# A change to a kernel

A Trainium2 kernel in raw Bass. Each change is traced through the code before it is run; then its result is given, and at the end why.

## The inputs

From the reference program:

~~~python
D_MODEL = 1024
BATCH = 1
SEQ = 512
DEPTH = 2
EPS = 1e-6
RWKV_HEADS = 8
RWKV_HEAD_DIM = 64
RWKV_DIM = RWKV_HEADS * RWKV_HEAD_DIM
DECAY_LORA = 64
AAA_LORA = 64
GATE_LORA = 160
RWKV_IN = 3 * RWKV_DIM + DECAY_LORA + AAA_LORA + GATE_LORA
GN_EPS = 64e-5
MLA_HEADS = 4
MLA_NOPE = 64
MLA_ROPE = 32
MLA_QK = MLA_NOPE + MLA_ROPE
MLA_V = 64
MLA_DIM = MLA_HEADS * MLA_V
Q_LORA = 192
KV_LORA = 128
MLA_IN = Q_LORA + KV_LORA + MLA_ROPE
ROPE_THETA = 10000.0
Q_BLOCK = 128
GMLP_GROUPS = 4
GMLP_GROUP_DIM = 64
GMLP_DIM = GMLP_GROUPS * GMLP_GROUP_DIM
CHUNK = 128
GMLP_IN = 2 * GMLP_DIM
N_IN = RWKV_IN + MLA_IN + GMLP_IN
D_MIX = RWKV_DIM + MLA_DIM + GMLP_DIM
MEM_TOKENS = 256
MEM_HEADS = 4
MEM_HEAD_DIM = 64
MEM_DIM = MEM_HEADS * MEM_HEAD_DIM
N_GROUPS = 4
EXPERTS_PER_GROUP = 8
N_EXPERTS = N_GROUPS * EXPERTS_PER_GROUP
TOP_K = 2
D_EXPERT = 512
MOE_BLOCK = 128
kernel_name = 'hybrid_rwkv7_mla_gmlp_memxattn_hmoe'
~~~

The reference program's inputs, by name, type and shape:

~~~text
x: float32 [1, 512, 1024]
mem: float32 [1, 256, 1024]
positions: int32 [1, 512]
norm_mix_g: float32 [2, 1024]
w_in: float32 [2, 1024, 2688]
shift_mu: float32 [2, 1824]
rwkv_w0: float32 [2, 512]
rwkv_w_up: float32 [2, 64, 512]
rwkv_a0: float32 [2, 512]
rwkv_a_up: float32 [2, 64, 512]
rwkv_g_up: float32 [2, 160, 512]
rwkv_k_k: float32 [2, 512]
rwkv_k_a: float32 [2, 512]
rwkv_r_k: float32 [2, 8, 64]
rwkv_ln_g: float32 [2, 512]
rwkv_ln_b: float32 [2, 512]
mla_q_norm_g: float32 [2, 192]
mla_w_uq: float32 [2, 192, 384]
mla_kv_norm_g: float32 [2, 128]
mla_w_ukv: float32 [2, 128, 512]
mla_q_g: float32 [2, 96]
mla_k_g: float32 [2, 96]
gmlp_v_norm_g: float32 [2, 256]
gmlp_ws: float32 [2, 4, 128, 128]
gmlp_b: float32 [2, 4, 128]
w_out: float32 [2, 1024, 1024]
mem_norm_g: float32 [1024]
mem_w_kv: float32 [1024, 512]
mem_k_g: float32 [64]
norm_mem_g: float32 [2, 1024]
mem_w_q: float32 [2, 1024, 256]
mem_q_g: float32 [2, 64]
mem_w_o: float32 [2, 256, 1024]
norm_ffn_g: float32 [2, 1024]
moe_w_group: float32 [2, 1024, 4]
moe_b_group: float32 [2, 4]
moe_w_expert: float32 [2, 1024, 32]
moe_b_expert: float32 [2, 32]
moe_w1: float32 [2, 32, 1024, 512]
moe_w3: float32 [2, 32, 1024, 512]
moe_w2: float32 [2, 32, 512, 1024]
~~~

## The kernel

This version passes the check below. Parts that the changes do not touch are left out, as marked.

~~~python
import numpy as np
import concourse.bass as bass
from concourse import mybir
from contextlib import ExitStack
F32 = mybir.dt.float32
I32 = mybir.dt.int32
ALU = mybir.AluOpType
ACT = mybir.ActivationFunctionType
AX = mybir.AxisListType.X
P = 128
DEPTH, SEQ, D = 2, 512, 1024
NT = SEQ // P
KD = D // P
# ... lines 14 to 17 left out
QK, NOPE, HALF = 96, 64, 16
NG, NE, EPG = 4, 32, 8
DE = 512
HM = DE // P
CAP = 64
# ... lines 23 to 34 left out
COLS = {}
# ... lines 36 to 39 left out
    COLS[_name] = _at
    _at += _n
NCOL = _at
class Chain:
    def __init__(self, sem):
        self.sem, self.n = sem, 0
    def on(self, eng):
        def step(ins):
            self.n += 1
            ins.then_inc(self.sem, 1)
            eng.wait_ge(self.sem, self.n)
        return step
def build(nc, xT_d, memT_d, pos_d, inv_d, colp_d, memcol_d, w_in_d, lora_d, gup_d, gup2_d, wuq_d, wukv_d, wsT_d,
          gb_d, w_out_d, wkv_d, wm_d, wr_d, br_d, we_d, out_d):
    ctx = ExitStack()
    with ctx:
# ... lines 56 to 60 left out
        def sem(name):
            stage.append(held[0].enter_context(nc.semaphore(name)))
            return stage[-1]
        def clear(some):
            nums = sorted(x.num for x in some)
            first = nums[0]
            for a, b in zip(nums, nums[1:] + [None]):
                if b != a + 1:
                    nc.sync.sem_clear(range(first, a + 1))
                    first = b
        def end_stage():
            clear(stage)
            nc.all_engine_barrier()
            held[0].close()
            stage.clear()
            held[0] = ExitStack()
# ... lines 77 to 81 left out
        def layer_sem(name):
            layer_sems.append(ctx.enter_context(nc.semaphore(name)))
            return layer_sems[-1]
        B = [ctx.enter_context(nc.psum_tensor(f"bank{i}", [P, 512], F32)) for i in range(8)]
        xT = sb("xT", [P, KD, SEQ])
        hT = sb("hT", [P, KD, SEQ])
        ring = sb("ring", [P, 6, 4096])
        arena = sb("arena", [P, 10880])
        ident = sb("ident", [P, P])
# ... lines 91 to 94 left out
        before = sb("before", [P, P])
# ... lines 96 to 105 left out
        epsc = sb("epsc", [P, 6])
        colp = sb("colp", [P, NCOL])
# ... lines 108 to 113 left out
        wr = sb("wr", [P, KD, NG + NE])
        brb = sb("brb", [P, NG + NE])
# ... lines 116 to 120 left out
        small = sb("small", [P, 640])
# ... lines 122 to 137 left out
        def col(name, i=0):
            return colp[:, COLS[name] + i:COLS[name] + i + 1]
        def keep_busy(bank, n, w):
            for _ in range(n):
                nc.tensor.matmul(bank[:, 0:w], ident[:, :], mask4[:, 0:w // P, :], start=True, stop=True)
# ... lines 143 to 149 stand in the diff
        s_e = [layer_sem(f"expert_weights{u}") for u in range(6)]
        ring_flat = ring[:, :, :].rearrange("p u n -> p (u n)")
# ... lines 152 to 164 stand in the diff
                eng.wait_ge(s_sqd, (n0 - 1) * KD + k)
                eng.tensor_tensor(acc, acc, sqb[:, k % 2, :], ALU.add).then_inc(s_sqd, 1)
            else:
                eng.tensor_copy(acc, sqb[:, 0, :]).then_inc(s_sqd, 1)
        def norm_mean(eng, acc):
            eng.wait_ge(s_sqd, 2 * KD)
            for i in range(NT):
                last = nc.tensor.matmul(B[7][:, i:i + 1], acc[:, i * P:(i + 1) * P], ones_mean[:, 0:1],
                                        start=True, stop=True)
            last.then_inc(s_nm, 1)
# ... lines 175 to 193 stand in the diff
                for i in range(NT):
                    last = nc.tensor.matmul(bank[32 * i:32 * i + 32, 0:P], head_pick[:, c, :],
                                            src[:, c, i * P:(i + 1) * P], start=c == 0, stop=c == RC - 1)
            return last
        def heads_given(bank, c, src):
            return nc.tensor.matmul(bank[:, :], head_give[:, c, :], src, start=True, stop=True)
# ... lines 200 to 214 left out
        def load_columns(eng, lay):
            eng.dma_start(colp[:, :], colp_d[lay].rearrange("a p n -> p (a n)")).then_inc(s_col, 16)
        def token_squares(eng, i, done, means):
            if i >= 2:
                eng.wait_ge(means, i - 1)
            eng.activation(sqx[i % 2], xT[:, :, i * P:(i + 1) * P], ACT.Square).then_inc(done, 1)
# ... lines 221 to 226 left out
        def token_root(eng, i, bank, means):
            eng.wait_ge(means, i + 1)
            eng.activation(rsx[:, i * P:(i + 1) * P], bank[:, 0:P], ACT.Sqrt,
                           bias=epsc[:, 0:1]).then_inc(s_rt, 1)
        def token_factors(eng, i):
            eng.wait_ge(s_rt, i + 1)
            eng.reciprocal(rsx[:, i * P:(i + 1) * P], rsx[:, i * P:(i + 1) * P]).then_inc(s_rr, 1)
# ... lines 234 to 252 left out
        def combine_flip(eng, i):
            eng.wait_ge(s_cb, i + 1)
            for half in range(2):
                for k in range(4):
                    kk = 4 * half + k
# ... lines 258 to 285 left out
        vch, ach, gch = Chain(s_vc), Chain(s_ac), Chain(s_gp)
# ... lines 287 to 297 left out
            def _(eng):
                eng.dma_start(memx, memT_d).then_inc(s_im, 16)
                eng.dma_start(smalli[:, 0:NT], pos_d).then_inc(s_in, 16)
                eng.dma_start(small[:, 0:HALF], inv_d).then_inc(s_in, 16)
                eng.dma_start(memcol, memcol_d).then_inc(s_in, 16)
                eng.dma_start(xT[:, :, :], xT_d).then_inc(s_ix, 16)
                load_columns(eng, slice(0, 1))
                eng.dma_start(wkv, wkv_d).then_inc(s_ik, 16)
                load_w_in(eng, slice(0, 1), (3, 1, 0, 2, 4, 5))
                eng.wait_ge(s_in, 16 * 3)
# ... lines 308 to 459 left out
        vch, ach, gch = Chain(s_vc), Chain(s_ac), Chain(s_gp)
        for layer in range(DEPTH):
# ... lines 462 to 471 left out
            nrm_sq = arena[:, 8704:9728].rearrange("p (a t) -> p a t", a=2)
            nrm_acc = arena[:, 9728:10240]
# ... lines 474 to 494 left out
            s_wp, s_ap, s_th, s_ta = sem("decay_lora"), sem("a_lora"), sem("decay_tanh"), sem("a_tanh")
# ... lines 496 to 784 left out
            s_lt, s_lc, s_l3 = sem("latent_means_flipped"), sem("latent_columns"), sem("latent_and_gmlp_roots")
# ... lines 786 to 1169 left out
                def _(eng):
                    eng.memset(gn_rs, 0.0).then_inc(s_gz, 1)
                    eng.wait_ge(s_gw, 16)
                    eng.tensor_tensor(wsm, wsm, mask4[:, 2:3, :].to_broadcast([P, 4, P]),
                                      ALU.mult).then_inc(s_ws, 1)
                    eng.wait_ge(s_gb, 64)
                    eng.wait_ge(s_ws, 1)
                @block.sync
                def _(eng):
                    eng.dma_start(wsm, wsT_d[lay].rearrange("a p g n -> p (a g) n")).then_inc(s_gw, 16)
                    for half in range(2):
                        for c in range(2):
                            eng.dma_start(gbb[64 * half:64 * half + 64, c, :],
                                          gb_d[lay, 2 * c + half, :].broadcast_to([64, P])).then_inc(s_gb, 16)
# ... lines 1184 to 1203 left out
                def _(eng):
                    for c in range(RC):
                        eng.wait_ge(s_gn2, c + 1)
                        eng.activation(X1[:, c, :], rT[:, c, :], ACT.Square).then_inc(s_gn3, 1)
                    eng.activation(small[:, 628:629], epsc[:, 0:1], ACT.Sqrt)
                    eng.wait_ge(s_gz, 1)
                    eng.wait_ge(s_gn6, 1)
                    root_by_tile(eng, gn_rs, gn_var).then_inc(s_gn5, 1)
# ... lines 1212 to 1250 left out
            w_out = ring[:, 3:5, :].rearrange("p u (k n) -> p (u k) n", k=4)
            wmq = ring_view(5, 0, 2048).rearrange("p (k n) -> p k n", k=KD)
            wmo = ring_view(5, 2048, 2048).rearrange("p (k n) -> p k n", k=2)
# ... lines 1254 to 1289 left out
            with nc.Block() as block:
                @block.sync
                def _(eng):
                    for z in range(2):
                        eng.dma_start(ring[:, 3 + z, :], w_out_d[lay, :, 4096 * z:4096 * z + 4096].rearrange("a p n -> p (a n)")
                                      ).then_inc(s_wo[z], 16)
                    eng.dma_start(ring[:, 5, :], wm_d[lay].rearrange("a p n -> p (a n)")).then_inc(s_wm, 16)
                @block.scalar
                def _(eng):
# ... lines 1299 to 1306 left out
                    for i in range(NT):
                        eng.wait_ge(s_up, 4 + i + 1)
                        src = B[(5 + i) % 8][:, :].rearrange("p (h n) -> p h n", h=HEADS)
                        eng.activation(k_sb[:, i, :, 0:NOPE], src[:, :, 0:NOPE], ACT.Copy,
                                       scale=lat[:, 2 * i + 1:2 * i + 2])
# ... lines 1312 to 1323 left out
                    for z in range(8):
                        eng.wait_ge(s_qt, z + 1)
                        dst = (qT if z < 4 else kTm)[0:QK, z % 4, :]
                        eng.activation(dst, B[z % 6][0:QK, :], ACT.Copy,
                                       scale=col("q_g" if z < 4 else "k_g")[0:QK, :]).then_inc(s_qc, 1)
# ... lines 1329 to 1447 left out
            nrm_sq = arena[:, 0:1024].rearrange("p (a t) -> p a t", a=2)
            nrm_acc = arena[:, 1024:1536]
            qx = arena[:, 1536:2560].rearrange("p (c t) -> p c t", c=2)
            qx_sq = arena[:, 2560:3584].rearrange("p (c t) -> p c t", c=2)
            Px = [arena[:, 3584 + 1024 * z:4608 + 1024 * z].rearrange("p (i m) -> p i m", i=NT) for z in range(2)]
            PXT = [arena[:, 5632 + 1024 * z:6656 + 1024 * z].rearrange("p (m q) -> p m q", m=2) for z in range(2)]
            oX = arena[:, 7680:8704].rearrange("p (c t) -> p c t", c=2)
# ... lines 1455 to 1457 left out
            s_o, s_or = sem("out_proj"), sem("out_added")
            s_wq = sem("query_weights_scaled")
            s_q0, s_q1, s_q2, s_q3, s_q4, s_q5 = (sem("xq_done"), sem("xq_squares"), sem("xq_mean"), sem("xq_root"),
                                                  sem("xq_copied"), sem("xq_factors"))
            s_xs, s_xm, s_xe, s_xn = sem("x_scores"), sem("x_max"), sem("x_probs"), sem("x_probs_normed")
            s_xf, s_xg, s_xv, s_xo = sem("x_flipped"), sem("x_flip_copied"), sem("x_pv"), sem("x_out")
# ... lines 1464 to 1474 left out
            def load_unit(eng, u, j, e, done):
                eng.dma_start(ring[:, (MORE_SLOTS[j] if u is None else 3 * u + j), :],
                              we_d[expert_row(e), :, j, :].rearrange("a p n -> p (a n)")).then_inc(done, 16)
            def query(eng, c, k0, k1):
                for k in range(k0, k1):
                    if c == 0:
                        eng.wait_ge(s_or, k + 1)
                    last = nc.tensor.matmul(B[4 + c][:, :], wmq[:, k, c * P:(c + 1) * P], xT[:, k, :], start=k == 0,
                                            stop=k == KD - 1)
                return last
            def query_sums(eng, c):
# ... lines 1486 to 1497 left out
            def scores_x(eng, c):
# ... lines 1499 to 1507 left out
            def flip_x(eng, h):
# ... lines 1509 to 1518 left out
            def pv_x(eng, c):
# ... lines 1520 to 1528 left out
            def exp_x(eng, h, i0, i1):
# ... lines 1530 to 1538 left out
            def copy_x(eng, h):
                for m in range(2):
                    eng.wait_ge(s_xf, 2 * h + m + 1)
                    if h >= 2 and m == 0:
                        eng.wait_ge(s_xv, 1)
                    eng.activation(PXT[h % 2][:, m, :], B[4 + m][:, :], ACT.Copy).then_inc(s_xg, 1)
            def out_x(eng, c):
                eng.wait_ge(s_xv, c + 1)
                eng.activation(oX[:, c, :], B[6 + c][:, :], ACT.Copy).then_inc(s_xo, 1)
            def max_x(eng, v, h):
                eng.wait_ge(s_xs, h // 2 + 1)
                for z in range(2):
                    last = eng.tensor_reduce(mxx[:, 4 * h + 2 * z:4 * h + 2 * z + 2],
                                             B[2 * (h % 2) + z][:, :].rearrange("p (i m) -> p i m", i=2), AX, ALU.max)
                v(last)
                eng.scalar_tensor_tensor(out=mxx[:, 4 * h:4 * h + 4], in0=mxx[:, 4 * h:4 * h + 4], scalar=-1.0,
                                         in1=xf[:, :, h], op0=ALU.mult, op1=ALU.mult).then_inc(s_xm, 1)
            def query_out(eng, c):
                eng.wait_ge(s_q1, c + 1)
                eng.tensor_scalar(qx[:, c, :], B[4 + c][:, :], col("xq_g"), SCX, ALU.mult, ALU.mult).then_inc(s_q4, 1)
            def query_root(eng, c):
                eng.wait_ge(s_q2, c + 1)
                eng.activation(xf[:, :, 2 * c:2 * c + 2], x_var[:, :, 2 * c:2 * c + 2], ACT.Sqrt,
                               bias=epsc[:, 5:6]).then_inc(s_q3, 1)
            def query_factors(eng, c):
                f = xf[:, :, 2 * c:2 * c + 2]
                eng.wait_ge(s_q3, c + 1)
                eng.reciprocal(f, f).then_inc(s_q5, 1)
                eng.wait_ge(s_q5, c + 1)
            def norm_x(eng, v, h):
                eng.wait_ge(s_xe, 4 * (h + 1))
                v(eng.reciprocal(smx[:, 4 * h:4 * h + 4], smx[:, 4 * h:4 * h + 4]))
# ... lines 1571 to 1675 stand in the diff
            selg = [arena[:, 4096 + 1024 * z:5120 + 1024 * z].rearrange("p (i s) -> p i s", i=NT) for z in range(2)]
            xgg = [hT[:, 4 * z:4 * z + 4, :].rearrange("p c t -> p (c t)").rearrange("p (k s) -> p k s", k=KD)
                   for z in range(2)]
# ... lines 1679 to 1684 left out
            lgT = arena[0:36, 9216:9728]
            xg0, spread = hT[:, 0, :], hT[:, 1, :]
            lg = arena[:, 9728:9872].rearrange("p (i n) -> p i n", i=NT)
# ... lines 1688 to 1696 left out
            MORE = 2 * SEQ // CAP
            more_e, more_b, more_n = smalli[0:1, 16:16 + MORE], smalli[0:1, 32:32 + MORE], smalli[0:1, 48:49]
            more_x, more_cum, more_c = cntf[0:1, :], small[0:1, 160:192], small[0:1, 224:256]
            more_f, more_s = small[0:1, 192:192 + MORE], small[0:1, 208:208 + MORE]
            more_t = arena[0:1, 9216:9216 + MORE * NE].rearrange("p (j e) -> p j e", e=NE)
            s_lt, s_ltc = sem("logits_by_expert"), sem("logits_copied")
            s_lg, s_ht, s_htc = sem("logits"), sem("h_flipped"), sem("h_token_major")
            s_gd, s_ge2, s_rt2, s_rk = sem("group_logits"), sem("group_exps"), sem("chosen"), sem("ranks")
            s_ed, s_ee = sem("expert_difference"), sem("expert_ratio")
            s_sel, s_g, s_ua = sem("selection"), sem("gathered"), sem("up_half_done")
            s_xg, s_mu, s_hr, s_th = sem("tokens_ready"), sem("up_done"), sem("up_copied"), sem("up_flipped")
            s_sg, s_hd, s_dn, s_ys = sem("silu_done"), sem("hidden_ready"), sem("down_done"), sem("rows_ready")
            s_ml = sem("overflow_list")
            s_yo = [sem(f"rows_written{u}") for u in range(2)]
            def bc(ap, n):
# ... lines 1712 to 1744 stand in the diff
                        for j in range(i):
                            nc.tensor.matmul(B[1][:, i * NE:(i + 1) * NE], ones[:, :], M[:, j, :], start=j == 0,
                                             stop=False)
                        nc.tensor.matmul(B[1][:, i * NE:(i + 1) * NE], before[:, :], M[:, i, :], start=i == 0,
                                         stop=True)
                    for i in range(NT):
                        last = nc.tensor.matmul(B[2][:, 0:NE], ones[:, :], M[:, i, :], start=i == 0,
                                                stop=i == NT - 1)
# ... lines 1753 to 1765 stand in the diff
                    eng.activation(ratio, ratio, ACT.Exp).then_inc(s_ee, 1)
# ... lines 1767 to 1776 stand in the diff
                        v(eng.scalar_tensor_tensor(out=t, in0=out, scalar=-1000.0, in1=row(slot_iota[:, 0:n], n),
                                                   op0=ALU.mult, op1=ALU.add))
                        v(eng.tensor_reduce(idx, t, AX, ALU.min))
                        v(eng.tensor_tensor(out, t, bc(idx, n), ALU.is_equal))
                    first_max(lg[:, :, 0:NG], NG, gmax, goh, gt)
                    v(eng.tensor_tensor(eg, lg[:, :, 0:NG], bc(gmax, NG), ALU.subtract))
# ... lines 1783 to 1844 left out
            def store_rows(eng, u, e):
                for half in range(2):
                    eng.dma_start(ys_d[bass.ds(e * CAP, CAP), 512 * half:512 * half + 512],
                                  ysb[u][CAP * half:CAP * half + CAP, :]).then_inc(s_yo[u], 16)
            def select(eng, z, ranks):
                return eng.tensor_tensor(selg[z].rearrange("p i (e s) -> p i e s", e=GE),
                                         slot_iota[:, 0:CAP].unsqueeze(1).unsqueeze(1).to_broadcast([P, NT, GE, CAP]),
                                         ranks.rearrange("p e i -> p i e").unsqueeze(3).to_broadcast([P, NT, GE, CAP]),
# ... lines 1853 to 1860 stand in the diff
                    eng.sem_inc(s_yo[0], 32)
                    eng.sem_inc(s_yo[1], 32)
                    def turn(g, u, ups, downs, first=False, last=False, up_e=None, down_e=None):
                        z, x = u % 2, 1 - u % 2
                        up_e = GE * g + (u + 3) if up_e is None else up_e
                        down_e = GE * g + (u + 2) if down_e is None else down_e
                        if ups:
# ... lines 1868 to 1870 left out
                            eng.wait_ge(s_mu, GE * g + (u + 2))
# ... lines 1872 to 1875 left out
                        if last and u == GE - 2 and layer < DEPTH - 1:
                            eng.wait_ge(s_ua, NE)
# ... lines 1878 to 1884 left out
                    eng.wait_ge(s_mu, 1)
# ... lines 1886 to 1902 left out
                    for z in range(2):
                        eng.wait_ge(s_yo[z], 32 * (NE // 2 + (2 if FINAL and z == 0 else 1)))
                @block.tensor
                def _(eng):
# ... lines 1907 to 1910 left out
                    def up(g, z, u, half):
                        w = u % 2
                        eng.wait_ge(s_e[3 * w + half], 32 * g + 16 * (u // 2 + 1))
                        pe_up_half(w, xgg[z][:, :, CAP * u:CAP * u + CAP], half, b_up[w]).then_inc(
                            (s_ua, s_mu)[half], 1)
                    def turn(g, z, u, more, ahead, first=False):
                        w = u % 2
                        if u == GE - 1 and ahead:
                            eng.wait_ge(s_xg, GE * g + 2 * GE)
                        nxt = (g, z, u + 1) if u < GE - 1 else (g + 1, 1 - z, 0)
                        if ahead and not first:
                            up(*nxt, 0)
                        eng.wait_ge(s_hr, GE * g + (u + 1))
                        pe_flip(b_flip[w], hr[w]).then_inc(s_th, 1)
                        if ahead and not first:
                            up(*nxt, 1)
                        if more:
                            if u == GE - 1:
                                eng.wait_ge(s_sel, g + 3)
                            eng.wait_ge(s_xg, GE * g + (u + 4))
                            gather_part(1 - z if u < GE - 1 else z, (u + 1) % GE)
                        eng.wait_ge(s_e[3 * w + 2], 32 * g + 16 * (u // 2 + 1))
                        eng.wait_ge(s_ys, GE * g + (u + 1))
                        eng.wait_ge(s_hd, GE * g + (u + 1))
                        pe_down(w, b_down[w], w).then_inc(s_dn, 1)
                    keep_busy(B[7], 8, P)
                    eng.wait_ge(s_sel, 1)
                    gather_part(0, 0)
                    gather_part(0, 1)
                    eng.wait_ge(s_xg, 2)
                    up(0, 0, 0, 0)
                    up(0, 0, 1, 0)
                    gather_part(0, 2)
                    gather_part(0, 3)
                    eng.wait_ge(s_xg, 4)
                    up(0, 0, 0, 1)
                    up(0, 0, 1, 1)
                    eng.wait_ge(s_sel, 2)
                    gather_part(1, 0)
                    for z in range(2):
                        for u in range(GE):
# ... lines 1952 to 1963 left out
                def _(eng):
                    def up_out(g, u):
                        w = u % 2
                        eng.wait_ge(s_mu, GE * g + (u + 1))
                        eng.activation(hr[w], b_up[w][:, :], ACT.Copy).then_inc(s_hr, 1)
                    def turn(g, u, ahead):
                        w = u % 2
                        eng.wait_ge(s_th, GE * g + (u + 1))
# ... lines 1972 to 1984 left out
                def _(eng):
                    eng.sem_inc(s_ys, 2)
                    select(eng, 0, rankm[:, 0:GE, :]).then_inc(s_sel, 1)
# ... lines 1988 to 1994 stand in the diff
                    v(eng.tensor_tensor(gates, oh1, bc(gate1, NE), ALU.mult))
                    v(eng.tensor_tensor(tmp, oh2, bc(gate2, NE), ALU.mult))
                    v(eng.tensor_tensor(gates, gates, tmp, ALU.add))
                    v(eng.memset(more_x, 0.0))
                    for b in range(1, SEQ // CAP):
                        v(eng.scalar_tensor_tensor(out=more_x, in0=more_c, scalar=float(b * CAP), in1=more_x,
# ... lines 2001 to 2015 left out
                    if FINAL:
# ... lines 2017 to 2019 left out
                        first = rankm[:, NE, :]
# ... lines 2021 to 2068 left out
            o_sem = {x: sem("more_" + x) for x in ("w", "sel", "g", "xr", "tx", "xg", "up", "hr", "th", "sg", "hid",
                                                   "dn", "ys", "sp", "spt", "spc", "add")}
            n_more = nc.values_load(more_n, min_val=0, max_val=MORE - 1)
            with nc.If(n_more > (1 if FINAL else 0)):
                with nc.Fori(1 if FINAL else 0, n_more) as j:
                    e = nc.values_load(smalli[0:1, bass.ds(16 + j, 1)], min_val=0, max_val=NE - 1)
                    b = nc.values_load(smalli[0:1, bass.ds(32 + j, 1)], min_val=1, max_val=SEQ // CAP - 1)
                    with nc.Block() as block:
                        @block.sync
                        def _(eng):
                            for j in range(3):
                                load_unit(eng, None, j, e, o_sem["w"])
                            eng.wait_ge(o_sem["w"], 48)
                        @block.tensor
                        def _(eng):
                            eng.wait_ge(o_sem["sel"], 1)
                            pe_gather0().then_inc(o_sem["g"], 1)
                            eng.wait_ge(o_sem["xr"], 1)
                            pe_flip(B[2], xr0).then_inc(o_sem["tx"], 1)
                            eng.wait_ge(o_sem["w"], 48)
                            eng.wait_ge(o_sem["xg"], 1)
                            pe_up0().then_inc(o_sem["up"], 1)
                            eng.wait_ge(o_sem["hr"], 1)
                            pe_flip(B[4], hr[0]).then_inc(o_sem["th"], 1)
                            eng.wait_ge(o_sem["hid"], 1)
                            pe_down(0, B[5], None).then_inc(o_sem["dn"], 1)
                            eng.wait_ge(o_sem["sp"], 1)
                            pe_flip(B[1], hr[1]).then_inc(o_sem["spt"], 1)
                            eng.wait_ge(o_sem["spc"], 1)
                            eng.wait_ge(o_sem["ys"], 1)
                            for k in range(KD):
                                rows = slice(CAP * (k // 4), CAP * (k // 4) + CAP)
                                nc.tensor.matmul(B[k][:, :], ysb[0][rows, (k % 4) * P:(k % 4 + 1) * P],
                                                 spread[rows, :], start=True,
                                                 stop=True).then_inc(o_sem["add"], 1)
                        @block.scalar
                        def _(eng):
                            eng.wait_ge(o_sem["g"], 1)
                            eng.activation(xr0, B[0][:, :], ACT.Copy).then_inc(o_sem["xr"], 1)
                            eng.wait_ge(o_sem["up"], 1)
                            eng.activation(hr[0], B[3][:, :], ACT.Copy).then_inc(o_sem["hr"], 1)
                            eng.wait_ge(o_sem["th"], 1)
                            eng.activation(sg[0], up_half(B[4], 0), ACT.Silu).then_inc(o_sem["sg"], 1)
                            eng.wait_ge(o_sem["spt"], 1)
                            eng.activation(spread, B[1][:, :], ACT.Copy).then_inc(o_sem["spc"], 1)
                        @block.vector
                        def _(eng):
                            eng.tensor_tensor(
                                sel0,
                                slot_iota[:, bass.ds(b * CAP, CAP)].unsqueeze(1).to_broadcast([P, NT, CAP]),
                                rankm[:, bass.ds(e, 1), :].rearrange("p a i -> p (a i)").unsqueeze(2)
                                .to_broadcast([P, NT, CAP]), ALU.is_equal).then_inc(o_sem["sel"], 1)
                            eng.wait_ge(o_sem["sel"], 1)
                            for half in range(2):
                                last = eng.tensor_tensor(
                                    hr[1].rearrange("p (i a s) -> p i a s", i=NT, a=2)[:, :, half, :], sel0,
# ... lines 2125 to 2131 stand in the diff
                            eng.tensor_copy(ysb[0], B[5][:, :]).then_inc(o_sem["ys"], 1)
                            for k in range(KD):
                                eng.wait_ge(o_sem["add"], k + 1)
                                eng.tensor_tensor(xT[:, k, :], xT[:, k, :], B[k][:, :], ALU.add)
                    clear(o_sem.values())
# ... lines 2137 to 2143 left out
        with nc.Block() as block:
            @block.gpsimd
            def _(eng):
                combine_gather(eng, ys_d)
            @block.scalar
            def _(eng):
                for i in range(NT):
                    combine_scale(eng, i, DEPTH)
            @block.vector
            def _(eng):
                combine_adds(eng, DEPTH)
            @block.tensor
            def _(eng):
                keep_busy(B[7], 10, 4 * P)
                for i in range(NT):
                    combine_flip(eng, i)
            @block.sync
            def _(eng):
                for i in range(NT):
                    eng.wait_ge(s_ca, 2 * i + 2)
                    eng.dma_start(out_d[:, :, i * P:(i + 1) * P], xT[:, :, i * P:(i + 1) * P]).then_inc(s_out, 16)
                eng.wait_ge(s_out, 16 * NT)
_F = np.float32
def pack(inputs):
    c = np.ascontiguousarray
    L = DEPTH
# ... lines 2170 to 2178 left out
    colp = np.concatenate([
# ... lines 2180 to 2190 left out
    wr = np.concatenate([i["moe_w_group"], i["moe_w_expert"]], 2).reshape(L, 8, P, NG + NE).transpose(0, 2, 1, 3)
# ... lines 2192 to 2230 left out
~~~

## The check

Each version is built for the chip and then run in the instruction-level simulator with its race detector on. The run must end, and the outputs must be finite and agree with the reference within bounds. A version can fail by a data race, a semaphore race, a deadlock, NaN or inf, wrong values, a read of memory that it has not written, or a refusal by the build. The simulator fills memory that was never written with NaN and refuses most reads of bytes that still belong to an earlier tile. The race detector takes semaphore waits and drains, with what follows from them, as order. Queue order serves between TensorE's matmuls and transposes, except in the row-tile case below; on another engine it does not order a compute instruction's write after an earlier compute instruction's read, whatever the distance. It also counts as data races, when nothing orders them, two engines on one PSUM bank and 32-partition quadrant, reads included; two matmuls from different row tiles of one tiling mode into one bank and quadrant; and two Pool instructions in which different Q7 cores both read or both write the same 16 partitions, the cores being counted from each operand's start partition. A wait on an engine's compute instruction covers its earlier compute instructions. Most reads of SBUF or PSUM bytes last written under another tensor's name are refused, padding included.

## Change 1, to the kernel above

~~~diff
--- before.py
+++ after.py
@@ -143,7 +143,7 @@
         s_par = layer_sem("params_loaded")
         s_sq, s_sqd = layer_sem("squares"), layer_sem("squares_summed")
         s_rt, s_h = layer_sem("norm_root"), layer_sem("h_ready")
-        s_rr, s_rb = layer_sem("norm_factors"), layer_sem("norm_factors_spread")
+        s_rr = layer_sem("norm_factors")
         s_nm = layer_sem("norm_means")
         s_wo = [layer_sem(f"w_out_loaded{z}") for z in range(2)]
         s_wm = layer_sem("w_mem_loaded")
@@ -152,13 +152,16 @@
         ins_flat = [ring_flat[:, UNIT_HOME[c]:UNIT_HOME[c] + KD * w] for c, w in enumerate(UNIT_W)]
         ins_units = [ap.rearrange("p (k n) -> p k n", k=KD) for ap in ins_flat]
         rs4 = small[:, 624:628]
-        def norm_squares(eng, n0, sqb, grown, then):
+        def norm_squares(eng, n0, sqb, grown, first, then):
+            if first is not None:
+                eng.activation(small[:, 628:629], epsc[:, 0:1], first)
             for k in range(KD):
                 eng.wait_ge(s_or, grown + k + 1)
                 if n0 > 1 or k >= 2:
                     eng.wait_ge(s_sqd, (n0 - 1) * KD + k - 1)
                 eng.activation(sqb[:, k % 2, :], xT[:, k, :], ACT.Square).then_inc(s_sq, 1)
-            eng.activation(small[:, 628:629], epsc[:, 0:1], then)
+            if then is not None:
+                eng.activation(small[:, 628:629], epsc[:, 0:1], then)
         def norm_add(eng, n0, k, sqb, acc):
             eng.wait_ge(s_sq, (n0 - 1) * KD + k + 1)
             if k:
@@ -175,19 +178,9 @@
         def norm_root(eng):
             eng.wait_ge(s_nm, 1)
             eng.activation(rs4, B[7][:, 0:NT], ACT.Sqrt, bias=epsc[:, 0:1]).then_inc(s_rt, 1)
-        def norm_spread(eng, bank=4):
-            eng.wait_ge(s_rr, NT + 1)
-            for i in range(NT):
-                last = nc.tensor.transpose(B[bank][:, i * P:(i + 1) * P],
-                                           rs4[:, i:i + 1].to_broadcast([P, P]), ident[:, :])
-            last.then_inc(s_rb, 1)
-        def norm_scale(eng, gain, bank=4):
+        def norm_factors(eng):
             eng.wait_ge(s_rt, NT + 1)
             eng.reciprocal(rs4, rs4).then_inc(s_rr, 1)
-            eng.wait_ge(s_rb, 1)
-            for k in range(KD):
-                eng.scalar_tensor_tensor(out=hT[:, k, :], in0=xT[:, k, :], scalar=col(gain, k), in1=B[bank][:, :],
-                                         op0=ALU.mult, op1=ALU.mult).then_inc(s_h, 1)
         head_give = ring[:, 5, 1536:2048].rearrange("p (c n) -> p c n", c=RC)
         def heads_summed(bank, src):
             for c in range(RC):
@@ -1571,105 +1564,6 @@
                 eng.tensor_tensor(Px[h % 2], Px[h % 2],
                                   smx[:, 4 * h:4 * h + 4].unsqueeze(2).to_broadcast([P, NT, MEM]),
                                   ALU.mult).then_inc(s_xn, 1)
-            with nc.Block() as block:
-                @block.sync
-                def _(eng):
-                    for j in range(3):
-                        load_unit(eng, 0, j, 0, s_e[j])
-                @block.gpsimd
-                def _(eng):
-                    eng.wait_ge(s_wm, 16)
-                    eng.tensor_tensor(wmq, wmq, colp[:, COLS["g_mem"]:COLS["g_mem"] + KD].unsqueeze(2)
-                                      .to_broadcast([P, KD, 2 * P]), ALU.mult).then_inc(s_wq, 1)
-                @block.tensor
-                def _(eng):
-                    for z in range(2):
-                        eng.wait_ge(s_wo[z], 16)
-                    for c in range(KD):
-                        if c >= 4:
-                            eng.wait_ge(s_or, c - 3)
-                        for k in range(KD):
-                            last = nc.tensor.matmul(B[c % 4][:, :], w_out[:, k, c * P:(c + 1) * P], hT[:, k, :],
-                                                    start=k == 0, stop=k == KD - 1)
-                        last.then_inc(s_o, 1)
-                    eng.wait_ge(s_wq, 1)
-                    query(eng, 0, 0, KD).then_inc(s_q0, 1)
-                    query(eng, 1, 0, 3)
-                    query_sums(eng, 0)
-                    scores_x(eng, 0)
-                    query(eng, 1, 3, KD).then_inc(s_q0, 1)
-                    keep_busy(B[6], 3, P)
-                    query_sums(eng, 1)
-                    flip_x(eng, 0)
-                    scores_x(eng, 1)
-                    flip_x(eng, 1)
-                    keep_busy(B[6], 4, P)
-                    pv_x(eng, 0)
-                    keep_busy(B[7], 6, P)
-                    flip_x(eng, 2)
-                    keep_busy(B[7], 4, P)
-                    flip_x(eng, 3)
-                    keep_busy(B[7], 4, P)
-                    pv_x(eng, 1)
-                    keep_busy(B[4], 2, P)
-                    eng.wait_ge(s_xo, 2)
-                    for c in range(KD):
-                        if c >= 4:
-                            eng.wait_ge(s_or, KD + c - 3)
-                        for k in range(2):
-                            last = nc.tensor.matmul(B[c % 4][:, :], wmo[:, k, c * P:(c + 1) * P], oX[:, k, :],
-                                                    start=k == 0, stop=k == 1)
-                        last.then_inc(s_o, 1)
-                    keep_busy(B[6], 6, P)
-                    norm_mean(eng, nrm_acc)
-                    keep_busy(B[6], 3, P)
-                @block.scalar
-                def _(eng):
-                    norm_squares(eng, 1, nrm_sq, 0, ACT.Sqrt)
-                    eng.wait_ge(s_q0, 1)
-                    eng.activation(qx_sq[:, 0, :], B[4][:, :], ACT.Square).then_inc(s_q1, 1)
-                    query_root(eng, 0)
-                    exp_x(eng, 0, 0, 4)
-                    exp_x(eng, 1, 0, 2)
-                    eng.wait_ge(s_q0, 2)
-                    eng.activation(qx_sq[:, 1, :], B[5][:, :], ACT.Square).then_inc(s_q1, 1)
-                    exp_x(eng, 1, 2, 4)
-                    query_root(eng, 1)
-                    eng.activation(small[:, 628:629], epsc[:, 2:3], ACT.Exp)
-                    copy_x(eng, 0)
-                    copy_x(eng, 1)
-                    exp_x(eng, 2, 0, 4)
-                    exp_x(eng, 3, 0, 4)
-                    out_x(eng, 0)
-                    copy_x(eng, 2)
-                    copy_x(eng, 3)
-                    out_x(eng, 1)
-                    norm_squares(eng, 2, nrm_sq, KD, ACT.Sqrt)
-                @block.vector
-                def _(eng):
-                    v = vch.on(eng)
-                    def add_out(first):
-                        for c in range(KD):
-                            eng.wait_ge(s_o, first + c + 1)
-                            eng.tensor_tensor(xT[:, c, :], xT[:, c, :], B[c % 4][:, :], ALU.add).then_inc(s_or, 1)
-                            if c:
-                                norm_add(eng, 1 + first // KD, c - 1, nrm_sq, nrm_acc)
-                        norm_add(eng, 1 + first // KD, KD - 1, nrm_sq, nrm_acc)
-                    add_out(0)
-                    query_out(eng, 0)
-                    query_factors(eng, 0)
-                    max_x(eng, v, 0)
-                    max_x(eng, v, 1)
-                    norm_x(eng, v, 0)
-                    query_out(eng, 1)
-                    query_factors(eng, 1)
-                    norm_x(eng, v, 1)
-                    max_x(eng, v, 2)
-                    max_x(eng, v, 3)
-                    norm_x(eng, v, 2)
-                    norm_x(eng, v, 3)
-                    add_out(KD)
-            end_stage()
             htok = arena[:, 0:4096].rearrange("p (i n) -> p i n", i=NT)
             GE = 4
             GS = GE * CAP
@@ -1712,33 +1606,89 @@
                 return ap.unsqueeze(2).to_broadcast([P, NT, n])
             def row(ap, n):
                 return ap.unsqueeze(1).to_broadcast([P, NT, n])
+            b_turn = (B[4], B[5], B[0], B[3])
+            def flip_h(eng, z):
+                if z >= 4:
+                    eng.wait_ge(s_htc, z - 3)
+                for k in range(4):
+                    kk = 4 * (z % 2) + k
+                    last = nc.tensor.transpose(b_turn[z % 4][:, k * P:(k + 1) * P],
+                                               xT[:, kk, (z // 2) * P:(z // 2 + 1) * P], ident[:, :])
+                last.then_inc(s_ht, 1)
             with nc.Block() as block:
                 @block.sync
                 def _(eng):
                     for j in range(3):
+                        load_unit(eng, 0, j, 0, s_e[j])
+                    eng.wait_ge(s_o, KD)
+                    for j in range(2):
                         load_unit(eng, 1, j, 1, s_e[3 + j])
+                    eng.wait_ge(s_o, 2 * KD)
+                    load_unit(eng, 1, 2, 1, s_e[5])
+                @block.gpsimd
+                def _(eng):
+                    eng.wait_ge(s_wm, 16)
+                    eng.tensor_tensor(wmq, wmq, colp[:, COLS["g_mem"]:COLS["g_mem"] + KD].unsqueeze(2)
+                                      .to_broadcast([P, KD, 2 * P]), ALU.mult).then_inc(s_wq, 1)
+                    eng.tensor_tensor(wr[:, :, :], wr[:, :, :], colp[:, COLS["g_ffn"]:COLS["g_ffn"] + KD].unsqueeze(2)
+                                      .to_broadcast([P, KD, NG + NE]), ALU.mult).then_inc(s_wq, 1)
                 @block.tensor
                 def _(eng):
-                    norm_spread(eng)
+                    for z in range(2):
+                        eng.wait_ge(s_wo[z], 16)
+                    for c in range(KD):
+                        if c >= 4:
+                            eng.wait_ge(s_or, c - 3)
+                        for k in range(KD):
+                            last = nc.tensor.matmul(B[c % 4][:, :], w_out[:, k, c * P:(c + 1) * P], hT[:, k, :],
+                                                    start=k == 0, stop=k == KD - 1)
+                        last.then_inc(s_o, 1)
+                    eng.wait_ge(s_wq, 1)
+                    query(eng, 0, 0, KD).then_inc(s_q0, 1)
+                    query(eng, 1, 0, 3)
+                    query_sums(eng, 0)
+                    scores_x(eng, 0)
+                    query(eng, 1, 3, KD).then_inc(s_q0, 1)
                     keep_busy(B[6], 3, P)
-                    for k in range(KD):
-                        eng.wait_ge(s_h, KD + k + 1)
-                        last = nc.tensor.matmul(B[0][0:36, :], wr[:, k, :], hT[:, k, :], start=k == 0, stop=k == KD - 1)
+                    query_sums(eng, 1)
+                    flip_x(eng, 0)
+                    scores_x(eng, 1)
+                    flip_x(eng, 1)
+                    keep_busy(B[6], 4, P)
+                    pv_x(eng, 0)
+                    keep_busy(B[7], 6, P)
+                    flip_x(eng, 2)
+                    keep_busy(B[7], 4, P)
+                    flip_x(eng, 3)
+                    keep_busy(B[7], 4, P)
+                    pv_x(eng, 1)
+                    keep_busy(B[4], 2, P)
+                    eng.wait_ge(s_xo, 2)
+                    eng.wait_ge(s_wq, 2)
+                    for c in range(KD + 2):
+                        if c < KD:
+                            if c >= 4:
+                                eng.wait_ge(s_or, KD + c - 3)
+                            for k in range(2):
+                                last = nc.tensor.matmul(B[c % 4][:, :], wmo[:, k, c * P:(c + 1) * P], oX[:, k, :],
+                                                        start=k == 0, stop=k == 1)
+                            last.then_inc(s_o, 1)
+                        if c >= 2:
+                            eng.wait_ge(s_or, KD + c - 1)
+                            last = nc.tensor.matmul(B[6][0:36, :], wr[:, c - 2, :], xT[:, c - 2, :], start=c == 2,
+                                                    stop=c == KD + 1)
                     last.then_inc(s_lt, 1)
-                    for z in range(2 * NT):
-                        if z == 2:
-                            eng.wait_ge(s_ltc, 1)
-                            for i in range(NT):
-                                last = nc.tensor.transpose(B[7][:, i * 36:(i + 1) * 36], lgT[:, i * P:(i + 1) * P],
-                                                           ident[0:36, 0:36])
-                            last.then_inc(s_lg, 1)
-                        if z >= 4:
-                            eng.wait_ge(s_htc, z - 3)
-                        for k in range(4):
-                            kk = 4 * (z % 2) + k
-                            last = nc.tensor.transpose(B[3 + z % 4][:, k * P:(k + 1) * P],
-                                                       hT[:, kk, (z // 2) * P:(z // 2 + 1) * P], ident[:, :])
-                        last.then_inc(s_ht, 1)
+                    flip_h(eng, 0)
+                    flip_h(eng, 1)
+                    norm_mean(eng, nrm_acc)
+                    eng.wait_ge(s_ltc, 1)
+                    eng.wait_ge(s_rt, NT + 1)
+                    for i in range(NT):
+                        last = nc.tensor.transpose(B[7][:, i * 36:(i + 1) * 36], lgT[:, i * P:(i + 1) * P],
+                                                   ident[0:36, 0:36])
+                    last.then_inc(s_lg, 1)
+                    for z in range(2, 2 * NT):
+                        flip_h(eng, z)
                     keep_busy(B[1], 3, 4 * P)
                     eng.wait_ge(s_rt2, 1)
                     for i in range(NT):
@@ -1753,13 +1703,34 @@
                     last.then_inc(s_rk, 1)
                 @block.scalar
                 def _(eng):
+                    norm_squares(eng, 1, nrm_sq, 0, None, ACT.Sqrt)
+                    eng.wait_ge(s_q0, 1)
+                    eng.activation(qx_sq[:, 0, :], B[4][:, :], ACT.Square).then_inc(s_q1, 1)
+                    query_root(eng, 0)
+                    exp_x(eng, 0, 0, 4)
+                    exp_x(eng, 1, 0, 2)
+                    eng.wait_ge(s_q0, 2)
+                    eng.activation(qx_sq[:, 1, :], B[5][:, :], ACT.Square).then_inc(s_q1, 1)
+                    exp_x(eng, 1, 2, 4)
+                    query_root(eng, 1)
+                    eng.activation(small[:, 628:629], epsc[:, 2:3], ACT.Exp)
+                    copy_x(eng, 0)
+                    copy_x(eng, 1)
+                    exp_x(eng, 2, 0, 4)
+                    exp_x(eng, 3, 0, 4)
+                    out_x(eng, 0)
+                    copy_x(eng, 2)
+                    copy_x(eng, 3)
+                    out_x(eng, 1)
+                    norm_squares(eng, 2, nrm_sq, KD, ACT.Sqrt, None)
+                    eng.wait_ge(s_lt, 1)
+                    eng.activation(lgT, B[6][0:36, :], ACT.Copy).then_inc(s_ltc, 1)
                     norm_root(eng)
-                    eng.wait_ge(s_lt, 1)
-                    eng.activation(lgT, B[0][0:36, :], ACT.Copy).then_inc(s_ltc, 1)
+                    eng.wait_ge(s_rr, NT + 1)
                     for z in range(2 * NT):
                         eng.wait_ge(s_ht, z + 1)
-                        eng.activation(htok[:, z // 2, 512 * (z % 2):512 * (z % 2) + 512], B[3 + z % 4][:, :],
-                                       ACT.Copy).then_inc(s_htc, 1)
+                        eng.activation(htok[:, z // 2, 512 * (z % 2):512 * (z % 2) + 512], b_turn[z % 4][:, :],
+                                       ACT.Copy, scale=rs4[:, z // 2:z // 2 + 1]).then_inc(s_htc, 1)
                     eng.wait_ge(s_gd, 1)
                     eng.activation(eg, eg, ACT.Exp).then_inc(s_ge2, 1)
                     eng.wait_ge(s_ed, 1)
@@ -1767,10 +1738,32 @@
                 @block.vector
                 def _(eng):
                     v = vch.on(eng)
-                    norm_scale(eng, "g_ffn")
+                    def add_out(first):
+                        for c in range(KD):
+                            eng.wait_ge(s_o, first + c + 1)
+                            eng.tensor_tensor(xT[:, c, :], xT[:, c, :], B[c % 4][:, :], ALU.add).then_inc(s_or, 1)
+                            if c:
+                                norm_add(eng, 1 + first // KD, c - 1, nrm_sq, nrm_acc)
+                        norm_add(eng, 1 + first // KD, KD - 1, nrm_sq, nrm_acc)
+                    add_out(0)
+                    query_out(eng, 0)
+                    query_factors(eng, 0)
+                    max_x(eng, v, 0)
+                    max_x(eng, v, 1)
+                    norm_x(eng, v, 0)
+                    query_out(eng, 1)
+                    query_factors(eng, 1)
+                    norm_x(eng, v, 1)
+                    max_x(eng, v, 2)
+                    max_x(eng, v, 3)
+                    norm_x(eng, v, 2)
+                    norm_x(eng, v, 3)
+                    add_out(KD)
+                    norm_factors(eng)
                     eng.wait_ge(s_lg, 1)
-                    v(eng.tensor_tensor(lg, B[7][:, 0:144].rearrange("p (i n) -> p i n", i=NT), row(brb[:, :], 36),
-                                        ALU.add))
+                    eng.wait_ge(s_rr, NT + 1)
+                    v(eng.tensor_tensor(lg, B[7][:, 0:144].rearrange("p (i n) -> p i n", i=NT), bc(rs4, 36), ALU.mult))
+                    v(eng.tensor_tensor(lg, lg, row(brb[:, :], 36), ALU.add))
                     def first_max(src, n, best, out, t):
                         v(eng.tensor_reduce(best, src, AX, ALU.max))
                         v(eng.tensor_tensor(out, src, bc(best, n), ALU.is_ge))
@@ -1853,8 +1846,11 @@
                                          ALU.is_equal)
             GROUPS = NE // GE
             b_up, b_flip, b_down, b_gather = B[0:2], B[2:4], B[4:6], B[6:8]
-            def xg_out(z, part):
-                return xgg[z][:, 2 * part:2 * part + 2, :].rearrange("p k s -> p (k s)")
+            def with_gain(eng, z, part, bank):
+                gain = colp[:, COLS["g_ffn"] + 2 * part:COLS["g_ffn"] + 2 * part + 2]
+                return eng.tensor_tensor(xgg[z][:, 2 * part:2 * part + 2, :],
+                                         bank[:, :].rearrange("p (k s) -> p k s", k=2),
+                                         gain.unsqueeze(2).to_broadcast([P, 2, GS]), ALU.mult)
             with nc.Block() as block:
                 @block.sync
                 def _(eng):
@@ -1988,7 +1984,7 @@
                     select(eng, 1, rankm[:, GE:2 * GE, :]).then_inc(s_sel, 1)
                     def gather_out(n, z, part):
                         eng.wait_ge(s_g, n)
-                        eng.tensor_copy(xg_out(z, part), b_gather[part % 2][:, :]).then_inc(s_xg, 1)
+                        with_gain(eng, z, part, b_gather[part % 2]).then_inc(s_xg, 1)
                     for part in range(GE):
                         gather_out(part + 1, 0, part)
                     v = vch.on(eng)
@@ -2125,7 +2121,11 @@
                                     gates[:, :, bass.ds(e, 1)].to_broadcast([P, NT, CAP]), ALU.mult)
                             last.then_inc(o_sem["sp"], 1)
                             eng.wait_ge(o_sem["tx"], 1)
-                            eng.tensor_copy(xg0, B[2][:, :]).then_inc(o_sem["xg"], 1)
+                            gain = colp[:, COLS["g_ffn"]:COLS["g_ffn"] + KD].rearrange("p (a j) -> p j a", a=2)
+                            eng.tensor_tensor(xg0.rearrange("p (j a s) -> p j a s", j=4, a=2),
+                                              B[2][:, :].rearrange("p (j a s) -> p j a s", j=4, a=2),
+                                              gain.unsqueeze(3).to_broadcast([P, 4, 2, CAP]),
+                                              ALU.mult).then_inc(o_sem["xg"], 1)
                             eng.wait_ge(o_sem["sg"], 1)
                             eng.tensor_tensor(hid[0], sg[0], up_half(B[4], 1), ALU.mult).then_inc(o_sem["hid"], 1)
                             eng.wait_ge(o_sem["dn"], 1)
~~~

### Trace

1. The diff, hunk by hunk.
   - `s_rb` goes.
   - `norm_squares` gains `first`, and `then` may be None (scratch `small[:,628:629]`).
   - `norm_spread` and `norm_scale` go; `norm_factors` leaves only the reciprocal of `rs4`.
   - The memory-attention block and its `end_stage()` go. Its body moves into the routing block, behind the routing definitions of views and semaphores.
   - `b_turn` is B4, B5, B0, B3, and `flip_h` transposes xT.
   - Sync loads ring slots 3, 4 and 5 behind `s_o`; Pool scales `wr` by `g_ffn`.
   - Logits accumulate in B6 from xT; Scalar scales `htok` by `rs4`; Vector multiplies the logits by `rs4`.
   - `with_gain` replaces the copy into `xgg`; the overflow path applies the gain to `xg0`.

2. PE banks at the join. The new loop runs c = 0..9.
   - c=0: out projection into B0.
   - c=2: projection into B2, then `wait_ge(s_or, KD + 1)` and logits k=0 with start=True into B6.
   - c=5: projection into B1 after s_or 10, then s_or 12 and logits k=3.
   - c=9: s_or 16, logits k=7 with stop.

   Could B6 still be read by `out_x(0)`? `eng.wait_ge(s_xo, 2)` precedes the loop, so both out copies are complete. The open group in B6 shares no bank with B0..B3, so no `first_mm` clears its bits.

3. `flip_h(0)` and `flip_h(1)` write B4 and B5, last read by Scalar in `copy_x(3)`. `out_x(1)` follows that on Scalar, so s_xo = 2 covers it. They read xT for k 0..7, which s_or 16 at c=9 covers. z=2 and z=3 write B0 and B3, whose Vector adds s_or 16 also covers. z=4 waits s_htc 1 and z=7 waits s_htc 4, each matching the previous user of that bank.

4. B7 takes the mean columns, is read by `norm_root`, and then takes the flipped logits. PE holds `eng.wait_ge(s_rt, NT + 1)` before the second write, and `s_rt` is raised by that very read. Is there a cycle? PE raises s_lt, flips, then raises s_nm. Scalar waits s_lt, raises s_ltc, waits s_nm, raises s_rt. Vector waits s_rt and raises s_rr; Scalar then waits s_rr. Every wait points backwards, so nothing here deadlocks.

5. `htok` is arena 0:4096, over `nrm_sq` (0:1024), `nrm_acc` (1024:1536), `qx`, `qx_sq` and `Px[0]`. Scalar's first write comes after s_rr = NT+1, which covers Vector's `norm_add` reads. `norm_mean`'s read of the accumulator is behind s_nm in `norm_root`, and PE's earlier reads are covered with it. lgT at 9216:9728 lies past the printed attention views, though lines 1455-1457 are left out.

6. Ring slots. Slots 3 and 4 hold `w_out`, read by the first eight projections; their loads wait s_o 8. Slot 5 holds `wmq` and `wmo`; its load waits s_o 16, after the last `wmo` matmul. Pool's write to `wmq` is before s_wq 1, which precedes the queries. `wr` is scaled before s_wq 2, which PE awaits. The wait for its original load is not printed.

7. Operands. `bc(rs4, 36)` is [128,4,36], like the B7 view, with one PSUM tensor input. `with_gain` has [128,2,256] on all three operands, with one input from PSUM. The overflow gain view is [128,4,2] broadcast to [128,4,2,64], 512 elements. These shapes are legal. Algebraically, unscaled xT gives logits times the per-token factor, and the gain goes either into `wr` or into the gathered columns, so the values agree.

8. Names are the other thing that moving a body alters. Do the attention helpers still meet the semaphores they were written for? The attention section assigns `s_xf, s_xg, s_xv, s_xo = sem("x_flipped"), sem("x_flip_copied"), ...`. The routing section assigns `s_xg, s_mu, s_hr, s_th = sem("tokens_ready"), ...`. Both remain. `copy_x` is a nested function that looks up `s_xg` when called. Before the change its calls ran ahead of the second assignment; now they run after it. Thus `...ACT.Copy).then_inc(s_xg, 1)` increments `tokens_ready`.

9. Count. `copy_x` is called for h = 0, 1, 2, 3 with m = 0, 1, giving 8 increments of `tokens_ready`. `pv_x`'s body is left out; if it waits on `s_xg`, it looks up the same variable, so the attention itself stays consistent. `s_xf`, `s_xv`, `s_xo`, `s_xs`, `s_xm`, `s_xe` and `s_xn` are not rebound in printed lines.

10. Is `tokens_ready` back at zero before the expert block? It is created ahead of the merged block with `s_sel`, `s_g` and `s_mu`, all of which the expert block uses. `end_stage()` clears and releases every stage semaphore, so one between the blocks would release those in use. The only removed boundary was the one ahead of their creation. Lines 1783-1844 are left out, but the printed ownership points to no clear, so the expert block opens with the value 8.

11. Expert block by hand. PE waits s_sel 1, issues `gather_part(0, 0)` and `gather_part(0, 1)`, then reaches `eng.wait_ge(s_xg, 2)`. With 8 already there, it passes at once. `up(0, 0, 0, 0)` reads `xgg[0][:, :, 0:64]`, which is in hT. Vector's `with_gain(eng, z, part, ...)` for part 0 has only just been released by s_g 1, and writes those hT bytes. Could the weight wait order them? It is `s_e[0]` from a DMA and says nothing of Vector. Next, `gather_part(0, 2)` should reuse B6, since `b_gather[part % 2]` is B6 for even parts, while Vector may be reading it for part 0. `wait_ge(s_xg, 4)` is met as well. In `turn`, g=0 u=0 waits for 4, again already met; u=3 waits for 8, met too.

12. Is this a semaphore race instead? Scalar's eight increments all end in the previous block and Vector's begin in the next, so the early passing is settled rather than dependent on which increment arrives. What lacks order is the memory: hT and probably B6/B7 between PE and Vector. hT holds finite old data, so NaN would not come first.

13. Weighing. Banks, arena, ring and wait chains of the merged block close on printed lines. The rebound `s_xg` leaves a surplus of 8 that removes the guard between `with_gain`'s write and `up`'s read. The forecast is a data race in layer 0's expert block, with wrong values as its consequence. The remaining doubt is a clear in the omitted lines.

Verdict before the run: it fails with a data race (chance of passing: 5 in 100).

### Result

The version failed with a data race.

~~~text
RaceCondition: Single-core race (core 0)
WRITE(hT) without proper synchronization with prior op READ(hT) which is PE instruction #1907, but this WRITE is only synchronized with PE instructions through #1897.
Prior Instruction I-4529 :  PE Matmult out=[dt.float32@bank0_set+32768:[[512, 64], [1, 512]]] in=[dt.float32@ring_set+2048:[[24576, 128], [1, 512]], dt.float32@hT_set:[[4096, 128], [1, 64]]] start_tensor_calc=True stop_tensor_calc=False tile_size=(128, 64) tile_position=(0, 64) 
Current Instruction I-5678 : DVE TensorTensor wait:S[gathered]>=1 out=[dt.float32@hT_set:[[4096, 128], [1, 512]]] in=[dt.float32@bank6_set:[[512, 128], [1, 512]], dt.float32@colp_set+16:[[75, 128], [1, 2], [0, 256]]] op=AluOpType.mult  update:S[tokens_ready]++1
~~~

## Trying a fix

Steps 8 to 11 found it: `copy_x` raises the rebound `tokens_ready` eight times, so PE's `eng.wait_ge(s_xg, 2)` passes early. PE #1907 reads hT, in `up(0, 0, 0, 0)`, while Vector's `with_gain` write, released by gathered>=1, is synchronized only through #1897.

~~~diff
--- before.py
+++ after.py
@@ -1599,5 +1599,5 @@
             s_ed, s_ee = sem("expert_difference"), sem("expert_ratio")
             s_sel, s_g, s_ua = sem("selection"), sem("gathered"), sem("up_half_done")
-            s_xg, s_mu, s_hr, s_th = sem("tokens_ready"), sem("up_done"), sem("up_copied"), sem("up_flipped")
+            s_tokens, s_mu, s_hr, s_th = sem("tokens_ready"), sem("up_done"), sem("up_copied"), sem("up_flipped")
             s_sg, s_hd, s_dn, s_ys = sem("silu_done"), sem("hidden_ready"), sem("down_done"), sem("rows_ready")
             s_ml = sem("overflow_list")
@@ -1845,4 +1845,5 @@
                                          ranks.rearrange("p e i -> p i e").unsqueeze(3).to_broadcast([P, NT, GE, CAP]),
                                          ALU.is_equal)
+            s_xg = s_tokens
             GROUPS = NE // GE
             b_up, b_flip, b_down, b_gather = B[0:2], B[2:4], B[4:6], B[6:8]
~~~

In the merged block `s_xg` now stays `x_flip_copied`; just before the expert block it becomes `tokens_ready`, which starts at zero. PE's waits for 2 and 4 then cover Vector's writes, while left-out users of either meaning keep their name. The merged block itself raised no earlier message. What could still fail is hidden behind this race: the overflow gain, the last expert turns, layer 1, or another name rebound in left-out lines. A pass is likely. Chance of passing: 84 in 100.

The patched version passed the check.

The pass confirms that the rebinding was the fault; the patched version was not run on a chip. The patch cures it: the helpers and the expert block each reach their own semaphore, no wait is added, and the whole merge stays. That left-out users of `s_xg` get the right meaning is a guess the forecast made; the pass agrees with it.

## Why change 1 failed

The rule is the check's: unordered accesses by two engines to the same bytes race when one of them writes, and a wait orders them only if the increments it counts come from the work it must cover or from something ordered after that work. Before the change the attention block ran ahead of the rebinding, so its calls touched `x_flip_copied`. A chip could be harmed too (not run): the Trainium skill's architecture page says engines run in parallel and synchronize only through semaphores, so the matmul can take old hT contents.

The trace in hindsight. The forecast before the run was right. Step 8 decided it by asking which semaphore the moved helpers reach, and steps 9 and 11 followed the surplus to the accesses that the message names. The recount agrees: 8 stray increments against waits of 2, 4, 4 and, at u=3, 8.

Step 10 rested on left-out lines, 1783-1844. The message settles that doubt as far as it matters, since the wait did not order the pair. Step 6 left the load of `wr` open. The patched version has the same scaling and ran clean in the simulator.

Step 11's second hazard, `gather_part(0, 2)` on B6, is likely only, since that body is not printed. In the patched version `eng.wait_ge(s_xg, 2)` again counts `with_gain` and guards it.

To carry over. When code is moved past later assignments in the same scope, list every name that it, and the nested functions it calls, look up when they run, and check whether an assignment now crossed rebinds it. For a rebound semaphore, count the stray increments against each wait on it.
